# A change to a kernel

A Trainium2 kernel in Tile. Each change is traced through the code before it is run; then its result is given, and at the end why.

## The inputs

From the reference program:

~~~python
D_MODEL = 2048
BATCH = 1
SEQ = 256
DEPTH = 2
N_A = DEPTH // 2
N_B = DEPTH - N_A
MEM_LEN = 256
RET_HEADS = 8
RET_DK = D_MODEL // 16
RET_DV = 2 * RET_DK
RET_CHUNK = 128
RET_THETA_BASE = 10000.0
DIL_CONFIG = ((128, 1), (512, 4), (2048, 16))
DIL_HEADS = 16
DIL_DH = D_MODEL // 16
DIL_BLOCK = 128
MEM_HEADS = 4
MEM_DH = D_MODEL // 8
EPS = 1e-6
RET_QK_W = RET_HEADS * RET_DK
RET_V_W = RET_HEADS * RET_DV
DIL_W = DIL_HEADS * DIL_DH
MEM_W = MEM_HEADS * MEM_DH
MIX_W_A = RET_V_W + MEM_W
MIX_W_B = DIL_W + MEM_W
IN_W_A = 2 * RET_QK_W + 2 * RET_V_W + 2 * MEM_W
IN_W_B = len(DIL_CONFIG) * DIL_W + DIL_W + 2 * MEM_W
KV_W = 2 * len(DIL_CONFIG) * DIL_W
kernel_name = "yoco_retention_dilated_hybrid"
_drawn_inputs = setup_inputs
def setup_inputs(seed: int = 0) -> dict:
    key = jax.random.key(seed)
    ks = jax.random.split(key, 14)
    f32 = jnp.float32
    def w(k, shape, fan_in):
        return jax.random.normal(k, shape, f32) * (fan_in ** -0.5)
    def gain(k, shape):
        return 1.0 + 0.02 * jax.random.normal(k, shape, f32)
    return {
        "x": jax.random.normal(ks[0], (BATCH, SEQ, D_MODEL), f32),
        "mem": jax.random.normal(ks[1], (BATCH, MEM_LEN, D_MODEL), f32),
        "norm_a": gain(ks[2], (N_A, D_MODEL)),
        "w_in_a": w(ks[3], (N_A, D_MODEL, IN_W_A), D_MODEL),
        "w_out_a": w(ks[4], (N_A, MIX_W_A, D_MODEL), MIX_W_A),
        "norm_b": gain(ks[5], (N_B, D_MODEL)),
        "w_in_b": w(ks[6], (N_B, D_MODEL, IN_W_B), D_MODEL),
        "w_out_b": w(ks[7], (N_B, MIX_W_B, D_MODEL), MIX_W_B),
        "w_mem_kv": w(ks[8], (DEPTH, D_MODEL, 2 * MEM_W), D_MODEL),
        "mem_norm_g": gain(ks[9], (D_MODEL,)),
        "kv_norm_g": gain(ks[10], (D_MODEL,)),
        "w_kv": w(ks[11], (D_MODEL, KV_W), D_MODEL),
        "final_norm_g": gain(ks[12], (D_MODEL,)),
    }
def setup_inputs(seed=0):
    import zlib
    import numpy as np
    out = dict(_drawn_inputs(seed))
    spreads = {}
    factors = {'norm_a': 3.069, 'norm_b': 8.0, 'mem_norm_g': 8.0, 'kv_norm_g': 8.0, 'final_norm_g': 2.906}
    for name, (base, spread) in spreads.items():
        noise = np.random.default_rng([zlib.crc32(name.encode()), seed]).standard_normal(out[name].shape)
        drawn = base * np.exp(spread * noise) if base else spread * noise
        out[name] = __import__('jax').numpy.asarray(drawn.astype(out[name].dtype))
    for name, factor in factors.items():
        out[name] = (out[name] * factor).astype(out[name].dtype)
    return out
~~~

## The kernel

This version passes the check below.

~~~python
from collections import deque
from contextlib import ExitStack
import concourse.bass as bass
import concourse.tile as tile
from concourse import mybir
from concourse._compat import with_exitstack
from concourse.masks import make_identity
F32 = mybir.dt.float32
F32R = mybir.dt.float32r
AF = mybir.ActivationFunctionType
ALU = mybir.AluOpType
AX = mybir.AxisListType
P = 128
D = 2048
S = 256
KT = D // P
EPS = 1e-6
ISQ = float(128.0) ** -0.5
AHEAD = 100
RAW = 6
BIG = 30
SPL = 5
@with_exitstack
def yoco_trunk_kernel(
    ctx: ExitStack,
    tc: tile.TileContext,
    x, xt, memt,
    w_ac, w_ar, w_oa, w_b, w_ob, w_mk, w_mv, w_kc, w_vs,
    g_a, g_b, g_mem, g_kv, g_f,
    rope, decay, mask, out,
):
    nc = tc.nc
    pe, act, dve, pool, sp = nc.tensor, nc.scalar, nc.vector, nc.gpsimd, nc.sync
    const = ctx.enter_context(tc.tile_pool(name="const", bufs=1))
    big = ctx.enter_context(tc.tile_pool(name="big", bufs=BIG))
    wraw = ctx.enter_context(tc.tile_pool(name="wraw", bufs=RAW))
    wspl = ctx.enter_context(tc.tile_pool(name="wspl", bufs=SPL))
    tmp = ctx.enter_context(tc.tile_pool(name="tmp", bufs=2))
    small = ctx.enter_context(tc.tile_pool(name="small", bufs=4))
    psum = ctx.enter_context(tc.tile_pool(name="psum", bufs=1, space=bass.MemoryType.PSUM))
    dram = ctx.enter_context(tc.tile_pool(name="dram", bufs=1, space=bass.MemoryType.DRAM))
    turns = {"acc": 0, "att": 0, "spill": 0}
    woven = deque()
    def big_tile(dt=F32):
        return big.tile([P, 4, 256], dt, name="big")
    def big_pair():
        return big_tile(F32R), big_tile(F32R)
    def cols_pair():
        return [big.tile([P, 2, 2, S], F32R, name="big") for _ in range(2)]
    def xh(part, a):
        return part[a // 2][:, a % 2, 0, :]
    def xl(part, a):
        return part[a // 2][:, a % 2, 1, :]
    def xhl(part, a):
        return part[a // 2][:, a % 2].rearrange("p h s -> p (h s)")
    def flat(t):
        return t.rearrange("p a b -> p (a b)")
    def rows(t):
        return flat(t).rearrange("p (t c) -> p t c", t=2)
    def half(t, i):
        return flat(t)[:, i * 512:(i + 1) * 512]
    def two(ps):
        return ps.rearrange("p (a b) -> p a b", a=2)
    def twice(b):
        return b.unsqueeze(1).to_broadcast([P, 2, S])
    def acc_tile(name=None):
        if name is None:
            name = ("acc0", "acc1")[0 if woven else turns["acc"] % 2]
            turns["acc"] += 1
        return psum.tile([P, 2, 2, S], F32, name=name)
    def bank():
        turns["att"] += 1
        if not woven and turns["att"] % 3 == 0:
            return acc_tile("acc2")[:, 0].rearrange("p h s -> p (h s)")
        return psum.tile([P, 512], F32, name="att", bufs=2)
    def split(hi, lo, src):
        act.copy(hi, src)
        dve.tensor_tensor(lo, src, hi.bitcast(F32), ALU.subtract)
    def mm3(o, ah, al, bh, bl, first, last):
        pe.matmul(o, lhsT=ah, rhs=bh, start=first, stop=False, skip_group_check=True)
        pe.matmul(o, lhsT=ah, rhs=bl, start=False, stop=False, skip_group_check=True)
        pe.matmul(o, lhsT=al, rhs=bh, start=False, stop=last, skip_group_check=True)
    pending = deque()
    def step():
        while pending:
            try:
                next(pending[0])
                return
            except StopIteration:
                pending.popleft()
    def drain():
        while pending:
            step()
    def weave(n=1):
        for _ in range(n):
            while woven:
                try:
                    next(woven[0])
                    break
                except StopIteration:
                    woven.popleft()
    gain = const.tile([P, 4, KT], F32, name="gain")
    GA, GB, GM, GK = range(4)
    act.dma_start(out=gain[:, GM, :], in_=g_mem)
    warm = small.tile([P, 2], F32, name="warm", bufs=1)
    dve.memset(warm, 0.0)
    act.activation(warm, warm, AF.Tanh)
    ones = const.tile([P, P], F32, name="ones")
    dve.memset(ones, 1.0)
    warm_ps = bank()
    for _ in range(10):
        pe.matmul(warm_ps[:, 0:P], lhsT=ones, rhs=ones, start=True, stop=True)
    ident = const.tile([P, P], F32, name="ident")
    make_identity(nc, ident)
    mhalf = const.tile([P, 2], F32, name="mhalf")
    dve.memset(mhalf, -0.5)
    for i, g in ((GA, g_a), (GB, g_b), (GK, g_kv)):
        pool.dma_start(out=gain[:, i, :], in_=g)
    rope_t = const.tile([P, 2, S], F32, name="rope_t")
    pool.dma_start(out=rope_t, in_=rope)
    mask_t = const.tile([P, 2, 512], F32, name="mask_t")
    pool.dma_start(out=mask_t, in_=mask)
    class Norm:
        def __init__(self, name):
            self.name = name
            self.n = 0
        def add(self, src):
            for i in range(src.shape[-1] // 512):
                sq = tmp.tile([P, 512], F32, name="sm")
                act.activation(sq, src[:, i * 512:(i + 1) * 512], AF.Square)
                for a in range(2):
                    sv = sq[:, a * S:(a + 1) * S]
                    if self.n == 0:
                        self.sq = const.tile([P, S], F32, name="sqsum")
                        dve.tensor_copy(self.sq, sv)
                    else:
                        dve.tensor_tensor(self.sq, self.sq, sv, ALU.add)
                    self.n += 1
                yield
        def finish(self):
            for _ in range(4):
                yield
            ps = bank()
            for t in range(2):
                pe.matmul(ps[:, t:t + 1], lhsT=self.sq[:, t * P:(t + 1) * P], rhs=ones[:, 0:1],
                          start=(t == 0), stop=(t == 1), skip_group_check=True)
            self.rstd(ps[:, 0:2])
            for _ in range(3):
                yield
            self.spread()
        def rstd(self, ss):
            self.r = const.tile([P, 2], F32, name=f"r_{self.name}")
            dve.tensor_scalar(self.r, ss, 1.0 / D, EPS, ALU.mult, ALU.add)
            pool.tensor_tensor(self.r, self.r, mhalf, ALU.pow)
        def spread(self):
            ps = bank()
            for t in range(2):
                dg = tmp.tile([P, 512], F32, name="p")[:, 0:P]
                dve.tensor_scalar(dg, ident, self.r[:, t:t + 1], None, ALU.mult)
                pe.matmul(ps[:, t * P:(t + 1) * P], lhsT=ones, rhs=dg, start=(t == 0), stop=(t == 1), skip_group_check=True)
            self.b = const.tile([P, S], F32, name="nb", bufs=2)
            act.copy(self.b, ps[:, 0:S])
        def factors(self):
            nm = self.name
            self.bh = const.tile([P, S], F32, name="nbh")
            dve.tensor_scalar(self.bh, self.b, 0.5, None, ALU.mult)
            for f, v in (("hr", 0.5), ("sc", 1.0 / 16.0), ("nsc", -1.0 / 16.0), ("nsd", -ISQ)):
                o = const.tile([P, 2], F32, name=f"{f}_{nm}")
                dve.tensor_scalar(o, self.r, v, None, ALU.mult)
                setattr(self, f, o)
    class SplitCols:
        def __init__(self, src, g):
            self.src, self.g, self.raw, self.parts = src, g, {}, {}
        def load(self, i):
            if i not in self.raw:
                self.raw[i] = big_tile()
                sp.dma_start(out=self.raw[i], in_=self.src[:, i])
            return self.raw[i]
        def halves(self, i):
            if i not in self.parts:
                rv = self.load(i)
                self.parts[i] = part = cols_pair()
                for a in range(4):
                    gs = gain[:, self.g, 4 * i + a:4 * i + a + 1]
                    act.activation(xh(part, a), rv[:, a, :], AF.Copy, scale=gs)
                    dve.scalar_tensor_tensor(xl(part, a), rv[:, a, :], gs, xh(part, a).bitcast(F32), ALU.mult, ALU.subtract)
                    yield
        def __getitem__(self, i):
            for _ in self.halves(i):
                pass
            return self.parts[i]
    class SplitMix:
        def __init__(self):
            self.m, self.parts = {}, {}
        def tile(self, j):
            self.m[j] = big_tile()
            return self.m[j]
        def halves(self, j):
            if j not in self.parts:
                self.parts[j] = part = cols_pair()
                for i in range(2):
                    split(part[i][:, :, 0, :], part[i][:, :, 1, :], self.m[j][:, 2 * i:2 * i + 2, :])
                    yield
        def __getitem__(self, j):
            for _ in self.halves(j):
                pass
            return self.parts[j]
    def split_weights(raw, g, k0, n, wh, wl):
        with tc.high_priority(AHEAD):
            if g is None:
                split(wh, wl, raw)
                return
            w = 1024 // n
            for i in range(n):
                cs = slice(i * w, (i + 1) * w)
                gs = gain[:, g, k0 + i:k0 + i + 1]
                act.activation(wh[:, cs], raw[:, cs], AF.Copy, scale=gs)
                dve.scalar_tensor_tensor(wl[:, cs], raw[:, cs], gs, wh[:, cs].bitcast(F32), ALU.mult, ALU.subtract)
    def weights(src, g, k0, n, keep=False):
        raw = wraw.tile([P, 1024], F32, name="raw")
        sp.dma_start(out=raw, in_=src)
        if keep:
            wh, wl = flat(big_tile(F32R)), flat(big_tile(F32R))
        else:
            wh = wspl.tile([P, 1024], F32R, name="wh")
            wl = wspl.tile([P, 1024], F32R, name="wl")
        split_weights(raw, g, k0, n, wh, wl)
        w = 1024 // n
        return [(wh[:, i * w:(i + 1) * w], wl[:, i * w:(i + 1) * w]) for i in range(n)]
    def dense_cols_first(xs, xsrc, w, evict):
        ps = [acc_tile(), acc_tile()]
        for j in range(4):
            xs.raw[j] = big_tile()
            raw = [wraw.tile([P, 1024], F32, name="raw") for _ in range(2)]
            for a in range(4):
                cs = slice(a * S, (a + 1) * S)
                us = slice((a % 2) * 512, (a % 2) * 512 + 512)
                sp.dma_start(out=xs.raw[j][:, a, :], in_=xsrc[:, j, a, :])
                sp.dma_start(out=raw[a // 2][:, us].rearrange("p (i c) -> p i c", i=2), in_=w[0, :, j, :, cs].rearrange("i p c -> p i c"))
            halves = xs.halves(j)
            for u in range(2):
                wt = wspl.tile([P, 1024], F32R, name="wh")
                lt = wspl.tile([P, 1024], F32R, name="wl")
                for b in range(2):
                    a = 2 * u + b
                    us = slice(b * 512, (b + 1) * 512)
                    next(halves, None)
                    split(wt[:, us], lt[:, us], raw[u][:, us])
                    wh, wl = wt[:, us], lt[:, us]
                    part = xs.parts[j]
                    first, last = j == 0 and a == 0, j == 3 and a == 3
                    for ct in range(4):
                        c2 = slice(ct * P, (ct + 1) * P)
                        o = ps[ct // 2][:, ct % 2]
                        pe.matmul(o.rearrange("p h s -> p (h s)"), lhsT=wh[:, c2], rhs=xhl(part, a),
                                  start=first, stop=False, skip_group_check=True)
                        pe.matmul(o[:, 0, :], lhsT=wl[:, c2], rhs=xh(part, a), start=False, stop=last, skip_group_check=True)
            for _ in halves:
                pass
        for i in range(2):
            evict(i, ps[i])
    def dense_cols(xs, w, c, evict, g=None, name=None):
        for i in range(2):
            if woven and i:
                ps = [psum.tile([P, 512], F32, name="att", bufs=2).rearrange("p (c h s) -> p c h s", c=1, h=2) for _ in range(2)]
                at = [p[:, 0] for p in ps]
            else:
                ps = acc_tile(name if i == 0 else None)
                at = [ps[:, ct] for ct in range(2)]
            for j in range(4):
                part = xs[j]
                for a, (wh, wl) in enumerate(weights(w[c, i, j], g, 4 * j, 4)):
                    first, last = j == 0 and a == 0, j == 3 and a == 3
                    for ct in range(2):
                        cs = slice(ct * P, (ct + 1) * P)
                        pe.matmul(at[ct].rearrange("p h s -> p (h s)"), lhsT=wh[:, cs], rhs=xhl(part, a),
                                  start=first, stop=False, skip_group_check=True)
                        pe.matmul(at[ct][:, 0, :], lhsT=wl[:, cs], rhs=xh(part, a),
                                  start=False, stop=last, skip_group_check=True)
                    if a % 2:
                        step()
                weave((2, 2, 1, 0)[j])
            if woven:
                with tc.high_priority(AHEAD // 2):
                    evict(i, ps)
                weave(3)
            else:
                evict(i, ps)
    def combine(raw, out):
        for jj in range(2):
            x11, x21 = raw[jj][:, :, 0:P], raw[jj][:, :, P:S]
            x12, x22 = raw[jj + 2][:, :, 0:P], raw[jj + 2][:, :, P:S]
            last = {}
            for name, u, v in ((5, x21, x22), (7, x21, x11), (6, x11, 5), (3, x12, 6)):
                d = tmp.tile([P, 4, P], F32, name=("sm", "p")[name % 2 if name != 5 else 0])
                dve.tensor_tensor(d, u, last.get(v) if isinstance(v, int) else v, ALU.subtract)
                last[name] = d
                t = big.tile([P, 2, 4, P], F32R, name="big")
                split(t[:, 0], t[:, 1], d)
                out[name, jj] = t
                yield
    def strassen(parts, comb, w, done, banks=[]):
        if not banks:
            t1, t2 = acc_tile("acc1"), acc_tile("acc2")
            banks.extend(t[:, i].rearrange("p h s -> p (h s)") for t in (t1, t2) for i in range(2))
        def own(kh, t):
            return lambda kt: (xh(parts[2 * kh + kt // 4], kt % 4)[:, t * P:(t + 1) * P], xl(parts[2 * kh + kt // 4], kt % 4)[:, t * P:(t + 1) * P])
        def com(n):
            return lambda kt: (comb[n, kt // 4][:, 0, kt % 4, :], comb[n, kt // 4][:, 1, kt % 4, :])
        def load(q, d):
            t = wraw.tile([P, 1024], F32, name="raw")
            sp.dma_start(out=t, in_=w[q, d])
            return t
        def ahead(f, *args):
            with tc.high_priority(AHEAD):
                f(*args)
        def product(ps, src, x, d, start, stop):
            wh = wspl.tile([P, 1024], F32R, name="wh")
            wl = wspl.tile([P, 1024], F32R, name="wl")
            ahead(split, wh, wl, src)
            for i in range(2):
                h, l = x(2 * d + i)
                cs = slice(i * 512, (i + 1) * 512)
                first, last = start and i == 0, stop and i == 1
                pe.matmul(ps, lhsT=h, rhs=wh[:, cs], start=first, stop=False, skip_group_check=True)
                pe.matmul(ps, lhsT=h, rhs=wl[:, cs], start=False, stop=False, skip_group_check=True)
                pe.matmul(ps, lhsT=l, rhs=wh[:, cs], start=False, stop=last, skip_group_check=True)
        b0, b1, b2, b3 = banks
        banks[:3] = [b2, b0, b1]
        keep = []
        o1, o2 = rows(big_tile()), rows(big_tile())
        for d in range(4):
            w11, w12, w22 = (load(q, d) for q in range(3))
            s1, s2 = flat(big_tile()), flat(big_tile())
            ahead(dve.tensor_tensor, s1, w11, w12, ALU.add)
            ahead(dve.tensor_tensor, w12, w12, w22, ALU.add)
            ahead(dve.tensor_tensor, s2, s1, w22, ALU.add)
            keep.append(s2)
            f, l = d == 0, d == 3
            product(b0, w12, com(7), d, f, l)
            if l:
                with tc.high_priority(2 * AHEAD):
                    c7 = tmp.tile([P, 512], F32, name="p12")
                    act.copy(c7, b0)
            yield
            product(b1, s1, com(5), d, f, l)
            if l:
                with tc.high_priority(2 * AHEAD):
                    c5 = tmp.tile([P, 512], F32, name="p")
                    act.copy(c5, b1)
            yield
            product(b2, w22, com(3), d, f, l)
            yield
            product(b3, w11, own(0, 0), d, f, l)
            if l:
                with tc.high_priority(2 * AHEAD):
                    dve.tensor_tensor(c5, c5, b3, ALU.subtract)
                    dve.tensor_tensor(o1[:, 1, :], b3, c7, ALU.subtract)
                    dve.tensor_tensor(o2[:, 0, :], b2, c5, ALU.add)
                    dve.tensor_tensor(o2[:, 1, :], c7, c5, ALU.add)
            yield
        for d in range(4):
            w21, s2 = load(3, d), keep[d]
            f, l = d == 0, d == 3
            product(b0, s2, com(6), d, f, l)
            if l:
                with tc.high_priority(2 * AHEAD):
                    for o, op in ((o2[:, 0, :], ALU.add), (o2[:, 1, :], ALU.add), (o1[:, 1, :], ALU.subtract)):
                        dve.tensor_tensor(o, o, b0, op)
            yield
            ahead(dve.tensor_tensor, s2, s2, w21, ALU.add)
            product(b1, s2, own(1, 1), d, f, l)
            if l:
                with tc.high_priority(2 * AHEAD):
                    dve.tensor_tensor(o1[:, 1, :], o1[:, 1, :], b1, ALU.add)
            yield
            product(b3, w21, own(1, 0), d, False, l)
            if l:
                with tc.high_priority(2 * AHEAD):
                    act.copy(o1[:, 0, :], b3)
                    done(o1, o2)
            yield
    def dense(xs, w, c, g=None, order=(0, 1, 2, 3), both=None, after=None):
        pt = acc_tile().rearrange("p t h s -> p t (h s)")
        ps = [pt[:, t, :] for t in range(2)]
        n = 4 * len(order)
        k = 0
        late = []
        def row_part(t, part, a, wh, wl, first, last):
            ts = slice(t * P, (t + 1) * P)
            pe.matmul(ps[t], lhsT=xh(part, a)[:, ts], rhs=wh, start=first, stop=False)
            pe.matmul(ps[t], lhsT=xh(part, a)[:, ts], rhs=wl, start=False, stop=False)
            pe.matmul(ps[t], lhsT=xl(part, a)[:, ts], rhs=wh, start=False, stop=last)
        for j in order:
            if len(order) > 4 and j == order[-1]:
                drain()
            part = xs[j]
            for u in range(2):
                keep = both is not None and k >= both
                for a, (wh, wl) in enumerate(weights(w[c, j, u], g, 4 * j + 2 * u, 2, keep), 2 * u):
                    first, last = k == 0, k == n - 1
                    k += 1
                    row_part(0, part, a, wh, wl, first, last)
                    if keep:
                        late.append((1, part, a, wh, wl, first, last))
                    else:
                        row_part(1, part, a, wh, wl, first, last)
                    step()
                    if len(order) > 4 and k % 2 == 0:
                        step()
        if after is not None:
            after(ps[0])
        for args in late:
            row_part(*args)
        return ps
    def fold(out, ps, f=1.0):
        o = two(out)
        parts = [(o[:, c:c + 1], p) for c, p in enumerate(ps)] if isinstance(ps, list) else [(o, ps)]
        for v, p in parts:
            if f == 1.0:
                act.copy(v, p[:, :, 1, :])
                dve.tensor_tensor(v, p[:, :, 0, :], v, ALU.add)
            else:
                act.activation(v, p[:, :, 1, :], AF.Copy, scale=f)
                dve.scalar_tensor_tensor(v, p[:, :, 0, :], f, v, ALU.mult, ALU.add)
    def cols_plain(*job):
        o = big_tile()
        dense_cols(*job[:3], lambda i, ps: fold(half(o, i), ps), *job[3:])
        return o
    def cols_plain2(*job):
        h, l = big_pair()
        def evict(i, ps):
            s_ = tmp.tile([P, 512], F32, name="sm")
            fold(s_, ps)
            split(half(h, i), half(l, i), s_)
        dense_cols(*job[:3], evict, *job[3:])
        return h, l
    def cols_scaled(b, *job, name=None):
        o = big_tile()
        def evict(i, ps):
            fold(half(o, i), ps)
            if b is not None:
                scale_half(o, i, b)
        dense_cols(*job[:3], evict, *job[3:], name=name)
        return o
    def scale_half(o, i, b):
        dve.tensor_tensor(two(half(o, i)), two(half(o, i)), twice(b), ALU.mult)
    def split_big(o):
        h, l = big_pair()
        split(flat(h), flat(l), flat(o))
        return h, l
    def rows_scaled(ps, r):
        o = rows(big_tile())
        for t in range(2):
            act.activation(o[:, t, :], ps[t], AF.Copy, scale=r[:, t:t + 1])
        return o
    def rows_scaled2(ps, r):
        h, l = big_pair()
        h, l = rows(h), rows(l)
        for t in range(2):
            act.activation(h[:, t, :], ps[t], AF.Copy, scale=r[:, t:t + 1])
            dve.scalar_tensor_tensor(l[:, t, :], ps[t], r[:, t:t + 1], h[:, t, :].bitcast(F32), ALU.mult, ALU.subtract)
        return h, l
    def gate_rows(ps, hr):
        o = rows(big_tile())
        for t in range(2):
            act.activation(o[:, t, :], ps[t], AF.Tanh, scale=hr[:, t:t + 1])
            dve.scalar_tensor_tensor(o[:, t, :], o[:, t, :], 1.0, ps[t], ALU.add, ALU.mult)
        return o
    def gate_cols(bh, *job):
        o = big_tile()
        def evict(i, ps):
            hv = half(o, i)
            fold(hv, ps, 0.5 if bh is None else 1.0)
            if bh is not None:
                dve.tensor_tensor(two(hv), two(hv), twice(bh), ALU.mult)
            th = tmp.tile([P, 512], F32, name="sm")
            act.activation(th, hv, AF.Tanh)
            dve.scalar_tensor_tensor(hv, th, 1.0, hv, ALU.add, ALU.mult)
        dense_cols(*job[:3], evict, *job[3:])
        return o
    def rotary(cosr, sinr, *job):
        h, l = big_pair()
        def evict(i, ps):
            z = tmp.tile([P, 512], F32, name="p12")
            fold(z, ps)
            s_ = two(z)
            a = tmp.tile([P, 2, S], F32, name="p")
            b = tmp.tile([P, 2, S], F32, name="sm")
            dve.tensor_tensor(a, s_, twice(cosr), ALU.mult)
            dve.tensor_tensor(b[0:64], s_[64:128], twice(sinr)[64:128], ALU.mult)
            dve.tensor_tensor(b[64:128], s_[0:64], twice(sinr)[0:64], ALU.mult)
            dve.tensor_tensor(flat(a), flat(a), flat(b), ALU.add)
            split(half(h, i), half(l, i), flat(a))
        dense_cols(*job[:3], evict, *job[3:])
        return h, l
    def mem_attention(q, k, v, gt, nrm, m):
        ph, pl = big_pair()
        ps_p = {}
        def scores(t):
            ts = slice(t * P, (t + 1) * P)
            ps = bank()
            for hd in range(2):
                for dt in range(2):
                    i = 2 * hd + dt
                    mm3(ps[:, hd * S:(hd + 1) * S], q[0][:, i, ts], q[1][:, i, ts], k[0][:, i, :], k[1][:, i, :], i == 0, i == 3)
            mx = small.tile([P, 2], F32, name="mx")
            dve.reduce_max(mx, two(ps), AX.X)
            nm = small.tile([P, 2], F32, name="nm")
            dve.tensor_scalar(nm, mx, nrm.nsc[:, t:t + 1], None, ALU.mult)
            p = tmp.tile([P, 512], F32, name="p")
            ls = small.tile([P, 2], F32, name="ls")
            for hd in range(2):
                act.activation(p[:, hd * S:(hd + 1) * S], ps[:, hd * S:(hd + 1) * S], AF.Exp,
                               bias=nm[:, hd:hd + 1], scale=nrm.sc[:, t:t + 1], accum_out=ls[:, hd:hd + 1])
            rl = small.tile([P, 2], F32, name="rl")
            dve.reciprocal(rl, ls)
            for hd in range(2):
                hs = slice(hd * S, (hd + 1) * S)
                dve.tensor_scalar(p[:, hs], p[:, hs], rl[:, hd:hd + 1], None, ALU.mult)
            ps_p[t] = p
        def turn(t):
            pt = bank()
            for i in range(4):
                pe.transpose(pt[:, i * P:(i + 1) * P], ps_p[t][:, i * P:(i + 1) * P], ident)
            pv = pt.rearrange("p (a b) -> p a b", a=4)
            ts = slice(t * P, (t + 1) * P)
            split(ph[:, :, ts], pl[:, :, ts], pv)
        def mixed(hd):
            po = bank()
            for dt in range(2):
                cs = slice(hd * S + dt * P, hd * S + (dt + 1) * P)
                for mt in range(2):
                    mm3(po[:, dt * S:(dt + 1) * S], v[0][:, mt, cs], v[1][:, mt, cs], ph[:, 2 * hd + mt, :], pl[:, 2 * hd + mt, :],
                        dt == 0 and mt == 0, dt == 1 and mt == 1)
            dve.tensor_tensor(half(m, hd), po, half(gt, hd), ALU.mult)
        scores(0)
        yield
        scores(1)
        yield
        yield
        turn(0)
        yield
        turn(1)
        yield
        yield
        mixed(0)
        yield
        mixed(1)
        yield
    def retention(h0, u, q, k, v, gt, hr, m):
        sd, mx = {}, {}
        def scores(i):
            dc = tmp.tile([P, 512], F32, name="sm")
            sp.dma_start(out=dc, in_=decay[h0 + i])
            ps = bank()
            for kt in range(2):
                ks = slice(kt * P, (kt + 1) * P)
                mm3(ps[:, kt * S:(kt + 1) * S], k[0][:, u + i, ks], k[1][:, u + i, ks], q[0][:, u + i, :], q[1][:, u + i, :], kt == 0, kt == 1)
            s = tmp.tile([P, 512], F32, name="p")
            dve.tensor_tensor(s, ps, dc, ALU.mult)
            sh = tmp.tile([P, 2, S], F32R, name="ph")
            sl = tmp.tile([P, 2, S], F32R, name="pl")
            split(flat(sh), flat(sl), s)
            sd[i] = (sh, sl)
        def values(i):
            sh, sl = sd[i]
            es = slice(i * S, (i + 1) * S)
            po = bank()
            for t in range(2):
                ts = slice(t * P, (t + 1) * P)
                for kt in range(2):
                    mm3(po[:, t * S:(t + 1) * S], sh[:, kt, ts], sl[:, kt, ts], v[0][:, kt, es], v[1][:, kt, es],
                        t == 0 and kt == 0, t == 1 and kt == 1)
            sq = small.tile([P, 2], F32, name="sq")
            junk = tmp.tile([P, 512], F32, name="sm")
            for t in range(2):
                act.activation(junk[:, t * S:(t + 1) * S], po[:, t * S:(t + 1) * S], AF.Square, accum_out=sq[:, t:t + 1])
            cf = small.tile([P, 2], F32, name="cf")
            dve.tensor_scalar(cf, sq, 1.0 / 256.0, EPS, ALU.mult, ALU.add)
            pool.tensor_tensor(cf, cf, mhalf[:, 0:2], ALU.pow)
            dve.tensor_tensor(cf, cf, hr, ALU.mult)
            mx[i] = tmp.tile([P, 512], F32, name="p12")
            for t in range(2):
                dve.scalar_tensor_tensor(mx[i][:, t * S:(t + 1) * S], po[:, t * S:(t + 1) * S], cf[:, t:t + 1], gt[:, t, es],
                                         ALU.mult, ALU.mult)
        def turn(i):
            ps = bank()
            for dt in range(2):
                for t in range(2):
                    pe.transpose(ps[:, dt * S + t * P:dt * S + (t + 1) * P], mx[i][:, t * S + dt * P:t * S + (dt + 1) * P], ident)
            act.copy(half(m, i), ps)
        scores(0)
        yield
        scores(1)
        yield
        yield
        values(0)
        yield
        values(1)
        yield
        yield
        turn(0)
        yield
        turn(1)
        yield
    def dilated(q, k, v, gt, nsd, m):
        ps_p, pt_ = {}, {}
        def scores(hd, t):
            ts = slice(t * P, (t + 1) * P)
            ps = bank()
            mm3(ps[:, 0:S], q[0][0][:, hd, ts], q[0][1][:, hd, ts], k[0][0][:, hd, :], k[0][1][:, hd, :], True, False)
            for i in (1, 2):
                pe.matmul(ps[:, P + i * P:2 * P + i * P], lhsT=q[i][:, hd, ts], rhs=k[i][:, hd, ts],
                          start=False, stop=(i == 2), skip_group_check=True)
            sm = tmp.tile([P, 512], F32, name="sm")
            mn = small.tile([P, 1], F32, name="mn")
            dve.tensor_tensor_reduce(out=sm, in0=ps, in1=mask_t[:, t, :], scale=nsd[:, t:t + 1], scalar=3.0e38,
                                     op0=ALU.add, op1=ALU.min, accum_out=mn)
            p = tmp.tile([P, 512], F32, name="p")
            ls = small.tile([P, 1], F32, name="ls1")
            act.activation(p, sm, AF.Exp, bias=mn, scale=-1.0, accum_out=ls)
            rl = small.tile([P, 1], F32, name="rl1")
            dve.reciprocal(rl, ls)
            dve.tensor_scalar(p, p, rl, None, ALU.mult)
            ps_p[hd, t] = p
        def turn(hd, t):
            ts = slice(t * P, (t + 1) * P)
            if t == 0:
                pt_[hd] = (tmp.tile([P, 2, S], F32R, name="ph"), tmp.tile([P, 2, S], F32R, name="pl"),
                           tmp.tile([P, 2, S], F32, name="p12"))
            ph, pl, p12 = pt_[hd]
            pt = bank()
            for i in range(4):
                pe.transpose(pt[:, i * P:(i + 1) * P], ps_p[hd, t][:, i * P:(i + 1) * P], ident)
            pv = pt.rearrange("p (a b) -> p a b", a=4)
            split(ph[:, :, ts], pl[:, :, ts], pv[:, 0:2, :])
            act.copy(p12[:, :, ts], pv[:, 2:4, :])
        def mixed(hd):
            hs = slice(hd * P, (hd + 1) * P)
            ph, pl, p12 = pt_[hd]
            po = bank()[:, 0:S]
            for kt in range(2):
                mm3(po, v[0][0][:, kt, hs], v[0][1][:, kt, hs], ph[:, kt, :], pl[:, kt, :], kt == 0, False)
            for i in (1, 2):
                for t in range(2):
                    ts = slice(t * P, (t + 1) * P)
                    pe.matmul(po[:, ts], lhsT=v[i][:, t, hs], rhs=p12[:, i - 1, ts], start=False, stop=(i == 2 and t == 1),
                              skip_group_check=True)
            dve.tensor_tensor(m[:, hd, :], po, gt[:, hd, :], ALU.mult)
        units = [(hd, t) for hd in range(4) for t in range(2)]
        for n in range(len(units) + 4):
            if n < len(units):
                scores(*units[n])
                yield
            if 0 <= n - 1 < len(units):
                hd, t = units[n - 1]
                turn(hd, t)
                yield
            if n >= 3 and n % 2 == 1 and (n - 3) // 2 < 4:
                mixed((n - 3) // 2)
                yield
    def turn_cols(xr, yt):
        for i in range(2):
            ps = bank()
            for ct in range(2):
                for t in range(2):
                    cs = slice((2 * i + ct) * P, (2 * i + ct + 1) * P)
                    pe.transpose(ps[:, ct * S + t * P:ct * S + (t + 1) * P], xr[:, t, cs], ident)
            act.copy(half(yt, i), ps)
            yield
    class Scaled:
        def __init__(self, g):
            self.g, self.src, self.raw, self.parts, self.gens = g, {}, {}, {}, {}
        def start(self, j):
            self.gens[j] = self.make(j)
            return self.gens[j]
        def make(self, j):
            self.raw[j] = big_tile()
            self.parts[j] = part = cols_pair()
            for i in range(2):
                for a in (2 * i, 2 * i + 1):
                    gs = gain[:, self.g, 4 * j + a:4 * j + a + 1]
                    dve.tensor_scalar(self.raw[j][:, a, :], self.src[j][:, a, :], gs, None, ALU.mult)
                split(part[i][:, :, 0, :], part[i][:, :, 1, :], self.raw[j][:, 2 * i:2 * i + 2, :])
                yield
        def __getitem__(self, j):
            for _ in self.gens[j]:
                pass
            return self.parts[j]
    def spill(t):
        d = dram.tile([P, 1024], F32, name=f"spill{turns['spill']}")
        turns["spill"] += 1
        pool.dma_start(out=d, in_=t)
        return d
    def fetch(d):
        t = big_tile()
        pool.dma_start(out=flat(t), in_=d)
        return t
    n_m, n_x = Norm("m"), Norm("x")
    ms = SplitCols(memt, GM)
    xs = SplitCols(xt, GA)
    def stats_m():
        for i in range(4):
            yield from n_m.add(flat(ms.raw[i]))
        yield from n_m.finish()
        yield
        for i in range(2):
            scale_half(mk0, i, n_m.b)
            yield
        mk_a.append(split_big(mk0))
        yield
    def stats_x():
        for i in range(4):
            yield from n_x.add(flat(xs.raw[i]))
        yield from n_x.finish()
        yield
        n_x.factors()
        dve.tensor_tensor(cosr, cosr, n_x.b, ALU.mult)
        dve.tensor_tensor(sinr, sinr, n_x.b, ALU.mult)
        yield
        for i in range(4):
            yield from xs.halves(i)
    mk_a = []
    cosr, sinr = rope_t[:, 0, :], rope_t[:, 1, :]
    mk0 = big_tile()
    dense_cols_first(ms, memt, w_mk[0, 0:1], lambda i, ps: fold(half(mk0, i), ps))
    pending.append(stats_m())
    mk1 = cols_scaled(None, ms, w_mk[0], 1, name="acc2")
    drain()
    for i in range(2):
        scale_half(mk1, i, n_m.b)
    mk_a.append(split_big(mk1))
    def load_x():
        for i in range(4):
            xs.load(i)
            for _ in range(4):
                yield
    pending.append(load_x())
    pending.append(stats_x())
    mv_a = [rows_scaled2(dense(ms, w_mv[0], c), n_m.r) for c in range(2)]
    drain()
    mix = SplitMix()
    for c in range(2):
        mq = cols_plain2(xs, w_ac, 4 + c)
        gm = gate_cols(n_x.bh, xs, w_ac, 6 + c)
        pending.append(mem_attention(mq, mk_a[c], mv_a[c], gm, n_x, mix.tile(4 + c)))
        pending.append(mix.halves(4 + c))
    for hg in range(2):
        qT = rotary(cosr, sinr, xs, w_ac, hg)
        kT = rotary(cosr, sinr, xs, w_ac, 2 + hg)
        for u in range(2):
            m = 2 * hg + u
            v = rows_scaled2(dense(xs, w_ar, m), n_x.r)
            gt = gate_rows(dense(xs, w_ar, 4 + m), n_x.hr)
            pending.append(retention(2 * m, 2 * u, qT, kT, v, gt, n_x.hr, mix.tile(m)))
            pending.append(mix.halves(m))
    x1, x1d = [], []
    yk, yb = Scaled(GK), Scaled(GB)
    ms2 = SplitCols(memt, GM)
    part = const.tile([P, 2, 4], F32, name="part")
    ORDER = (4, 5, 0, 1, 2, 3)
    for c in range(4):
        xr = rows(big_tile())
        sp.dma_start(out=xr, in_=x[:, :, c * 512:(c + 1) * 512])
        if c > 1:
            pending.append(ms2.halves(2 * c - 4))
            pending.append(ms2.halves(2 * c - 3))
        ps = dense(mix, w_oa, c, order=ORDER)
        for t in range(2):
            dve.tensor_tensor(xr[:, t, :], xr[:, t, :], ps[t], ALU.add)
            junk = tmp.tile([P, 512], F32, name="sm")
            act.activation(junk, xr[:, t, :], AF.Square, accum_out=part[:, t, c:c + 1])
        x1d.append(spill(xr.rearrange("p t c -> p (t c)")))
        x1.append(xr)
    n_y = Norm("y")
    for f, v in (("sc", 1.0 / 16.0), ("nsc", -1.0 / 16.0), ("nsd", -ISQ)):
        o = const.tile([P, 2], F32, name=f"{f}_y")
        dve.memset(o, v)
        setattr(n_y, f, o)
    comb = {}
    def make_y():
        ss = small.tile([P, 2], F32, name="ss")
        dve.tensor_reduce(ss, part, AX.X, ALU.add)
        n_y.rstd(ss)
        yield
        for c in range(4):
            for t in range(2):
                act.activation(x1[c][:, t, :], x1[c][:, t, :], AF.Copy, scale=n_y.r[:, t:t + 1])
            yield
            yk.src[c] = yb.src[c] = big_tile()
            yield from turn_cols(x1[c], yk.src[c])
            yield from yk.start(c)
    pending.append(make_y())
    mk_b = [spill(flat(cols_scaled(n_m.b, ms2, w_mk[1], c))) for c in range(2)]
    mv_b = [spill(rows_scaled(dense(ms2, w_mv[1], c), n_m.r).rearrange("p t c -> p (t c)")) for c in range(2)]
    drain()
    kd, vd = {}, {}
    def done(p):
        def f(o1, o2):
            for n, o in ((2 * p, o1), (2 * p + 1, o2)):
                vd[n // 4, n % 4] = spill(o.rearrange("p t c -> p (t c)"))
        return f
    pending.append(combine(yk.raw, comb))
    for i in range(3):
        for hg in range(4):
            kd[i, hg] = spill(flat(cols_plain(yk, w_kc, 4 * i + hg)))
            if not kd.keys() - {(0, 0)}:
                drain()
                for p in range(6):
                    woven.append(strassen(yk, comb, w_vs[p], done(p)))
    while woven:
        weave()
    mkb2, mvb2 = {}, {}
    def split_big_rows(o):
        h, l = big_pair()
        split(flat(h), flat(l), flat(o))
        return rows(h), rows(l)
    def split_kv(c):
        mkb2[c] = split_big(fetch(mk_b[c]))
        yield
        mvb2[c] = split_big_rows(fetch(mv_b[c]))
        yield
    for j in range(4):
        pending.append(yb.start(j))
    mix = SplitMix()
    for c in range(2):
        pending.append(split_kv(c))
        mq = cols_plain2(yb, w_b, 16 + c)
        drain()
        gm = gate_cols(None, yb, w_b, 18 + c)
        pending.append(mem_attention(mq, mkb2[c], mvb2[c], gm, n_y, mix.tile(4 + c)))
    for hg in range(4):
        q, k, v = [], [], []
        for i in range(3):
            q.append((cols_plain2 if i == 0 else cols_plain)(yb, w_b, 4 * i + hg))
            kk = fetch(kd[i, hg])
            k.append(split_big(kk) if i == 0 else kk)
            vv = fetch(vd[i, hg])
            v.append(split_big_rows(vv) if i == 0 else rows(vv))
        if hg == 3:
            pending.append(mix.halves(4))
            pending.append(mix.halves(5))
        gt = gate_cols(None, yb, w_b, 12 + hg)
        pending.append(dilated(q, k, v, gt, n_y.nsd, mix.tile(hg)))
    x1 = [rows(fetch(d)) for d in x1d]
    part2 = const.tile([P, 2, 4], F32, name="part")
    def finish_chunk(c, t, ps):
        y = x1[c][:, t, :]
        dve.tensor_tensor(y, y, ps, ALU.add)
        junk = tmp.tile([P, 512], F32, name="sm")
        act.activation(junk, y, AF.Square, accum_out=part2[:, t, c:c + 1])
    def gain_chunk(c, t, gf):
        y = x1[c][:, t, :]
        dve.tensor_tensor(y, y, gf, ALU.mult)
    def finish_rows(t, gf):
        ss = small.tile([P, 1], F32, name="ss1")
        dve.tensor_reduce(ss, part2[:, t, :], AX.X, ALU.add)
        r = small.tile([P, 1], F32, name="rf")
        dve.tensor_scalar(r, ss, 1.0 / D, EPS, ALU.mult, ALU.add)
        pool.tensor_tensor(r, r, mhalf[:, 0:1], ALU.pow)
        gain_chunk(3, t, gf)
        for c in range(4):
            y = x1[c][:, t, :]
            if c % 2:
                act.activation(y, y, AF.Copy, scale=r)
            else:
                dve.tensor_scalar(y, y, r, None, ALU.mult)
            sp.dma_start(out=out[:, t, c * 512:(c + 1) * 512], in_=y)
    for c in range(4):
        gf = tmp.tile([P, 512], F32, name="p12")
        sp.dma_start(out=gf, in_=g_f[0:1, c * 512:(c + 1) * 512].broadcast_to([P, 512]))
        if c < 3:
            ps = dense(mix, w_ob, c, order=ORDER)
            for t in range(2):
                finish_chunk(c, t, ps[t])
                gain_chunk(c, t, gf)
        else:
            def first_half(ps0):
                finish_chunk(3, 0, ps0)
                finish_rows(0, gf)
            ps = dense(mix, w_ob, c, order=ORDER, both=12, after=first_half)
            finish_chunk(3, 1, ps[1])
            finish_rows(1, gf)
def _perm(np):
    t = np.arange(S)
    p = (t % 4) * 64 + ((t // 4) % 4) * 16 + t // 16
    order = np.empty(S, np.int64)
    order[p] = t
    return order
def _tables(np):
    f = np.float32
    t = _perm(np)
    inv = (f(1.0) / (f(10000.0) ** np.linspace(0.0, 1.0, 64, dtype=f))).astype(f)
    ang = t.astype(f)[:, None] * inv[None, :]
    c, s = np.cos(ang).T.astype(f), np.sin(ang).T.astype(f)
    rope = np.empty((P, 2, S), f)
    rope[:64, 0], rope[64:, 0] = c, c
    rope[:64, 1], rope[64:, 1] = s, -s
    rel = t[None, :] - t[:, None]
    lg = np.log1p(-(f(2.0) ** (f(-5.0) - np.arange(8, dtype=f)))).astype(np.float64)
    dec = np.where(rel >= 0, np.exp(np.maximum(rel, 0)[None] * lg[:, None, None]), 0.0) * 128.0 ** -0.5
    decay = dec.astype(f).reshape(8, 2, P, S).transpose(0, 2, 1, 3)
    d = t[:, None] - t[None, :]
    ok = [(d >= 0) & (d <= 128)] + [(d >= 0) & (d % n == 0) for n in (4, 16)]
    mask = np.empty((P, 2, 512), f)
    for tt in range(2):
        r = slice(tt * P, (tt + 1) * P)
        mask[:, tt, 0:256] = np.where(ok[0][r], 0.0, -1e30)
        for i in (1, 2):
            mask[:, tt, P + i * P:2 * P + i * P] = np.where(ok[i][r, r], 0.0, -1e30)
    return rope, np.ascontiguousarray(decay), mask
_ORDER = ["x", "xt", "memt", "w_ac", "w_ar", "w_oa", "w_b", "w_ob", "w_mk", "w_mv", "w_kc", "w_vs",
          "g_a", "g_b", "g_mem", "g_kv", "g_f", "rope", "decay", "mask"]
def kernel(x, mem, norm_a, w_in_a, w_out_a, norm_b, w_in_b, w_out_b, w_mem_kv, mem_norm_g, kv_norm_g, w_kv, final_norm_g):
    import numpy as np
    import concourse.bacc as bacc
    from concourse.bass_utils import run_bass_kernel_spmd
    order = _perm(np)
    def cat(w, *spans):
        w = np.asarray(w)
        return np.concatenate([w[:, a:b] for a, b in spans], axis=1)
    def rblocks(w):
        w = np.asarray(w)
        k, c = w.shape
        return w.reshape(k // 512, 2, 2, P, c // 512, 512).transpose(4, 0, 1, 3, 2, 5).reshape(c // 512, k // 512, 2, P, 1024)
    def sblocks(w):
        w = np.asarray(w)
        k, c = w.shape
        w = w.reshape(2, k // 512, 2, P, c // 1024, 2, 512).transpose(4, 0, 5, 1, 3, 2, 6)
        return np.stack([w[:, 0, 0], w[:, 0, 1], w[:, 1, 1], w[:, 1, 0]], axis=1).reshape(c // 1024, 4, k // 512, P, 1024)
    def cblocks(w):
        w = np.asarray(w)
        k, c = w.shape
        return w.reshape(k // 512, 4, P, c // 512, 2, S).transpose(3, 4, 0, 2, 1, 5).reshape(c // 512, 2, k // 512, P, 1024)
    def token_rows(a):
        return a.reshape(2, P, D).transpose(1, 0, 2)
    def token_cols(a):
        return a.T.reshape(4, 4, P, S).transpose(2, 0, 1, 3)
    def col_gain(g):
        return np.asarray(g).reshape(KT, P).T
    xp, mp = np.asarray(x)[0][order], np.asarray(mem)[0]
    rope, decay, mask = _tables(np)
    data = {
        "x": token_rows(xp), "xt": token_cols(xp), "memt": token_cols(mp),
        "w_ac": cblocks(cat(w_in_a[0], (0, 2048), (6144, 8192))), "w_ar": rblocks(cat(w_in_a[0], (2048, 6144))),
        "w_oa": rblocks(w_out_a[0]), "w_b": cblocks(w_in_b[0]), "w_ob": rblocks(w_out_b[0]),
        "w_mk": np.stack([cblocks(cat(w_mem_kv[i], (0, 1024))) for i in range(2)]),
        "w_mv": np.stack([rblocks(cat(w_mem_kv[i], (1024, 2048))) for i in range(2)]),
        "w_kc": cblocks(cat(w_kv, (0, 2048), (4096, 6144), (8192, 10240))),
        "w_vs": sblocks(cat(w_kv, (2048, 4096), (6144, 8192), (10240, 12288))),
        "g_a": col_gain(norm_a[0]), "g_b": col_gain(norm_b[0]), "g_mem": col_gain(mem_norm_g), "g_kv": col_gain(kv_norm_g),
        "g_f": np.asarray(final_norm_g).reshape(1, D), "rope": rope, "decay": decay, "mask": mask,
    }
    nc = bacc.Bacc("TRN2", target_bir_lowering=False, num_devices=1, dynamic_dma_scratch_size=4096)
    arrays, args = {}, []
    for name in _ORDER:
        a = np.ascontiguousarray(data[name])
        arrays[f"in_{name}_dram"] = a
        args.append(nc.dram_tensor(f"in_{name}_dram", a.shape, mybir.dt.from_np(a.dtype), kind="ExternalInput").ap())
    args.append(nc.dram_tensor("out_0_dram", (P, 2, D), F32, kind="ExternalOutput").ap())
    with tile.TileContext(nc) as tc:
        yoco_trunk_kernel(tc, *args)
    r = run_bass_kernel_spmd(nc, [arrays], core_ids=[0])
    got = r.results[0]["out_0_dram"].transpose(1, 0, 2).reshape(S, D)
    res = np.empty_like(got)
    res[order] = got
    return res[None]
~~~

## The check

Each version is built for the chip and then run in the instruction-level simulator with its race detector on. The run must end, and the outputs must be finite and agree with the reference within bounds. A version can fail by a data race, a semaphore race, a deadlock, NaN or inf, wrong values, a read of memory that it has not written, or a refusal by the build. The simulator fills memory that was never written with NaN and refuses most reads of bytes that still belong to an earlier tile. Tile gives a tile its slot at its first write; tiles of one tag take their slots in the order in which the code first writes them, while other ready work may be reordered; a deadlock over slots is found when the kernel is built.

## Change 1, to the kernel above

~~~diff
--- before.py
+++ after.py
@@ -25,7 +25,7 @@
     ctx: ExitStack,
     tc: tile.TileContext,
     x, xt, memt,
-    w_ac, w_ar, w_oa, w_b, w_ob, w_mk, w_mv, w_kc, w_vs,
+    w_ac, w_ar, w_oa, w_b, w_ob, w_mk, w_mv, w_kc, w_vs, w_qs,
     g_a, g_b, g_mem, g_kv, g_f,
     rope, decay, mask, out,
 ):
@@ -41,6 +41,8 @@
     dram = ctx.enter_context(tc.tile_pool(name="dram", bufs=1, space=bass.MemoryType.DRAM))
     turns = {"acc": 0, "att": 0, "spill": 0}
     woven = deque()
+    banks = []
+    often = [False]
     def big_tile(dt=F32):
         return big.tile([P, 4, 256], dt, name="big")
     def big_pair():
@@ -277,7 +279,7 @@
                                   start=first, stop=False, skip_group_check=True)
                         pe.matmul(at[ct][:, 0, :], lhsT=wl[:, cs], rhs=xh(part, a),
                                   start=False, stop=last, skip_group_check=True)
-                    if a % 2:
+                    if a % 2 or often[0] and a:
                         step()
                 weave((2, 2, 1, 0)[j])
             if woven:
@@ -299,7 +301,7 @@
                 split(t[:, 0], t[:, 1], d)
                 out[name, jj] = t
                 yield
-    def strassen(parts, comb, w, done, banks=[]):
+    def strassen(parts, comb, w, done):
         if not banks:
             t1, t2 = acc_tile("acc1"), acc_tile("acc2")
             banks.extend(t[:, i].rearrange("p h s -> p (h s)") for t in (t1, t2) for i in range(2))
@@ -734,8 +736,7 @@
     def load_x():
         for i in range(4):
             xs.load(i)
-            for _ in range(4):
-                yield
+            yield
     pending.append(load_x())
     pending.append(stats_x())
     mv_a = [rows_scaled2(dense(ms, w_mv[0], c), n_m.r) for c in range(2)]
@@ -811,6 +812,31 @@
                     woven.append(strassen(yk, comb, w_vs[p], done(p)))
     while woven:
         weave()
+    banks.clear()
+    qd = {}
+    def turn_out(o, hg):
+        t = big_tile()
+        yield from turn_cols(o, t)
+        qd[1, hg] = spill(flat(t))
+    def done_q(p):
+        def f(o1, o2):
+            for n, o in enumerate((o1, o2)):
+                turns_q.append(turn_out(o, 2 * p + n))
+        return f
+    combq, turns_q = {}, []
+    for j in range(4):
+        pending.append(yb.start(j))
+    pending.append(combine(yb.raw, combq))
+    for hg in range(4):
+        qd[0, hg] = spill(flat(cols_plain(yb, w_b, hg)))
+        if hg == 0:
+            drain()
+            for p in range(2):
+                woven.append(strassen(yb, combq, w_qs[p], done_q(p)))
+    while woven:
+        weave()
+    banks.clear()
+    pending.extend(turns_q)
     mkb2, mvb2 = {}, {}
     def split_big_rows(o):
         h, l = big_pair()
@@ -821,28 +847,36 @@
         yield
         mvb2[c] = split_big_rows(fetch(mv_b[c]))
         yield
-    for j in range(4):
-        pending.append(yb.start(j))
     mix = SplitMix()
     for c in range(2):
         pending.append(split_kv(c))
-        mq = cols_plain2(yb, w_b, 16 + c)
+        mq = cols_plain2(yb, w_b, 12 + c)
         drain()
-        gm = gate_cols(None, yb, w_b, 18 + c)
+        gm = gate_cols(None, yb, w_b, 14 + c)
         pending.append(mem_attention(mq, mkb2[c], mvb2[c], gm, n_y, mix.tile(4 + c)))
+    def dil_job(hg, own):
+        got = [fetch(d) for d in (qd[0, hg], kd[0, hg], vd[0, hg])]
+        for _ in range(3):
+            yield
+        q, k, v = [split_big(got[0])], [split_big(got[1])], [split_big_rows(got[2])]
+        del got[:]
+        yield
+        q.append(fetch(qd[1, hg]))
+        for i in (1, 2):
+            k.append(fetch(kd[i, hg]))
+            v.append(rows(fetch(vd[i, hg])))
+        for _ in range(3):
+            yield
+        q.append(own[0])
+        yield from dilated(q, k, v, own[1], n_y.nsd, mix.tile(hg))
+    often[0] = True
     for hg in range(4):
-        q, k, v = [], [], []
-        for i in range(3):
-            q.append((cols_plain2 if i == 0 else cols_plain)(yb, w_b, 4 * i + hg))
-            kk = fetch(kd[i, hg])
-            k.append(split_big(kk) if i == 0 else kk)
-            vv = fetch(vd[i, hg])
-            v.append(split_big_rows(vv) if i == 0 else rows(vv))
+        own = [cols_plain(yb, w_b, 4 + hg)]
         if hg == 3:
             pending.append(mix.halves(4))
             pending.append(mix.halves(5))
-        gt = gate_cols(None, yb, w_b, 12 + hg)
-        pending.append(dilated(q, k, v, gt, n_y.nsd, mix.tile(hg)))
+        own.append(gate_cols(None, yb, w_b, 8 + hg))
+        pending.append(dil_job(hg, own))
     x1 = [rows(fetch(d)) for d in x1d]
     part2 = const.tile([P, 2, 4], F32, name="part")
     def finish_chunk(c, t, ps):
@@ -910,7 +944,7 @@
         for i in (1, 2):
             mask[:, tt, P + i * P:2 * P + i * P] = np.where(ok[i][r, r], 0.0, -1e30)
     return rope, np.ascontiguousarray(decay), mask
-_ORDER = ["x", "xt", "memt", "w_ac", "w_ar", "w_oa", "w_b", "w_ob", "w_mk", "w_mv", "w_kc", "w_vs",
+_ORDER = ["x", "xt", "memt", "w_ac", "w_ar", "w_oa", "w_b", "w_ob", "w_mk", "w_mv", "w_kc", "w_vs", "w_qs",
           "g_a", "g_b", "g_mem", "g_kv", "g_f", "rope", "decay", "mask"]
 def kernel(x, mem, norm_a, w_in_a, w_out_a, norm_b, w_in_b, w_out_b, w_mem_kv, mem_norm_g, kv_norm_g, w_kv, final_norm_g):
     import numpy as np
@@ -944,7 +978,7 @@
     data = {
         "x": token_rows(xp), "xt": token_cols(xp), "memt": token_cols(mp),
         "w_ac": cblocks(cat(w_in_a[0], (0, 2048), (6144, 8192))), "w_ar": rblocks(cat(w_in_a[0], (2048, 6144))),
-        "w_oa": rblocks(w_out_a[0]), "w_b": cblocks(w_in_b[0]), "w_ob": rblocks(w_out_b[0]),
+        "w_oa": rblocks(w_out_a[0]), "w_b": cblocks(cat(w_in_b[0], (0, 2048), (4096, 10240))), "w_qs": sblocks(cat(w_in_b[0], (2048, 4096))), "w_ob": rblocks(w_out_b[0]),
         "w_mk": np.stack([cblocks(cat(w_mem_kv[i], (0, 1024))) for i in range(2)]),
         "w_mv": np.stack([rblocks(cat(w_mem_kv[i], (1024, 2048))) for i in range(2)]),
         "w_kc": cblocks(cat(w_kv, (0, 2048), (4096, 6144), (8192, 10240))),
~~~

### Trace

1. Hunks in diff order.
 - New argument `w_qs`.
 - Function-level `banks` and `often`.
 - An extra `step()` condition in `dense_cols`.
 - `strassen` loses its `banks=[]` default.
 - `load_x` yields once per tile instead of four times.
 - A query phase follows the V phase: `yb.start`, `combine(yb.raw, combq)`, four spilled `cols_plain`, two `strassen` runs, `turn_out`. It touches tags `big`, `raw`, `wh`/`wl`, `sm`, `p`, `p12`, PSUM `acc0`-`acc2` and `att`, and eight new spills.
 - The `w_b` block numbers change, and `dil_job` replaces eager loading.
 - On the host, `w_b` loses columns 2048..4096, which go to `w_qs`.

2. Names and shapes. `_ORDER` puts `w_qs` directly after `w_vs`, as the signature does. `sblocks` of 2048 columns gives (2, 4, 4, 128, 1024). `strassen` reads `w[q, d]` with q up to 3, d up to 3, and p is 0 or 1, so all reads are in bounds.

3. Does each `w_b` block still hold the columns its reader wants? `IN_W_B` is 6144+2048+2048 = 10240. After the cut, 512-wide blocks 0-3 are q0, 4-7 q2, 8-11 the gate, 12-13 memory query, 14-15 memory gate. The code uses `hg`, `4 + hg`, `8 + hg`, `12 + c`, `14 + c`. All five match.

4. Is the layout of q1 right? `done_q(p)` numbers o1 as 2p and o2 as 2p+1, the order in which `sblocks` splits 1024 columns into two 512s, and the order that `done` uses for V. The outputs are token rows `[P, 2, 512]`. `turn_cols` transposes columns `(2*i+ct)*P` into offset `ct*S + t*P` of `half(t, i)`, so `t[:, a, s]` holds channel a*128+p of token s. That is what `q[i][:, hd, ts]` expects, and its dtype is F32, as `k[1]` is.

5. Who writes `yb.raw` and `yb.parts` before `combine` and `strassen` read them? For hg = 0, `yb[j]` exhausts each generator. Those same objects in `pending` then raise StopIteration and are popped. `combine` looks up `raw[jj]` only when it runs, behind the four starts. The steps of the hg = 0 column finish its 8 yields, and `drain()` guarantees it, before either `strassen` is queued. The source tiles in `yb.src` were written in `make_y`.

6. PSUM banks. After V, `banks` still points into old `acc1`/`acc2` tiles, while hg = 0 runs unwoven and may take a new `acc1`. Would a product write an old tile? `banks.clear()` precedes it, and `if not banks` is tested at the first `next`, so new tiles are taken. While woven, `acc_tile()` gives only `acc0` and `bank()` only `att`. Each strassen has 16+12 = 28 yields, 56 for both. Three woven columns weave 2*(5+3) = 16 each, 48; `while woven: weave()` does the rest. The final `done_q` therefore runs before `pending.extend(turns_q)`, so all four turns are listed.

7. Big slots in the query phase (30). Parts 8, `combq` 8, `keep` 4, `s1` 1, `o1`/`o2` 2, first run's outputs 2, column output 1: 26. In tmp, c5 and c7 share `p` and `p12` with nobody, because `pending` is empty. Afterwards the four outputs plus parts 8, mq 2 and the turned tile make 15.

8. Are `qd`, `kd` and `vd` filled before `dil_job` fetches? `turn_out` sits in `pending` ahead of `split_kv(0)`, and `drain()` after mq empties it, so `qd[1, 0..3]` exist. Each spill is a uniquely named DRAM tile, which Tile orders against its fetch. `own[1]` is appended before the job is queued.

9. Does each job finish before its mix is read? Steps per `dense_cols` are now 3*4*2 = 24, so 48 per hg. A job has 3+1+3+20 = 27 yields. hg = 0 absorbs `mem_attention`'s 8; hg = 1, 2, 3 absorb jobs 0, 1, 2. At hg = 3 job 2 makes 24 steps under q2, then 3 under the gate; the 4 yields of `mix.halves(4)` and `(5)` follow, 31 of 48. Job 3 runs in `dense(mix, w_ob, 0)`: 30 steps by the end of j = 2, then `drain()` before j = 3 is read. `mix.tile(3)` is called inside the job, so `m[3]` exists by then.

10. Big slots in the hg loop. A job holds q 4, k 4, v 4, gate 1 = 13. At hg = 3: parts 8, m4 and m5 2, m0 and m1 2, m2 1, job 13, new q2 and gate 2 = 28. In the first output projection: `x1` 4, split mixes 4 and 5 4, splits of 0 and 1 4, m2 and its split 3, job 13, m3 1 = 29. Under 30, with one to spare. At the job's start `got` is 3 tiles before the other ten exist, so that point is lower. The kept weights of c = 3 come after job 3 has ended.

11. `p12` has 2 slots, yet `gf` occupies one across `dense` c = 0 while job 3 keeps two `p12` tiles in `turn`. Does it block for ever? `turn(1, 0)`'s copy into its `p12` needs the slot of head 0, freed by `mixed(0)`. `mixed(0)` reads only head 0's tiles and needs one PSUM bank besides the one that the waiting turn holds; two `att` slots plus `acc2` supply it. The mixed work is ready and may go ahead of the blocked copy. The old code had hg = 3's `dilated` overlapping `gf` identically, so the diff adds no new cycle.

12. `load_x`. The 32 steps under mv now reach `xs.halves` earlier: 4 loads, 17 statistics yields, then about 11 halves. Live: memory parts 8, `mk_a` 4, raw 4, x parts 6, mv results 4 = 26. `sqsum` has one slot, but the memory norm's last read is traced before. `n_x.b` exists before the rotary tables are scaled, and `drain()` still follows.

13. Accuracy. q1 now comes from the seven-product form with high/low splits that V already uses. The score error grows by a small factor. The printed bound is not given, but nothing suggests a large deviation.

14. Weighing: no misplaced column, unwritten name or slot overrun was found. The riskiest access is job 3 overlapping the output projection at 29 of 30 slots with its late `mix.tile(hg)`; `drain()` before `order[-1]` closes the read, and the count closes the space. The forecast is a pass, with a slot deadlock as the residual risk.

Verdict before the run: it passes the check (chance of passing: 83 in 100).

### Result

The version passed the check. It also gave the right result on a Trainium2 chip.

## Why change 1 passed

A near version deadlocked:

~~~text
DeadlockException: Deadlock detected!
Tile big_13555 (needed by I-13556, InstDMACopy from kernel.py::699) is waiting for a slot of tag 'big' (without tag= or offset=, a tile's tag is its name) of pool 'big' (bufs=30); all of that tag's slots are held by big_10568, big_10569, big_10593, big_10594, big_10626, big_10627, big_10659, big_10660, big_12553, big_13039, big_13042, big_13043, big_13048, big_13049, big_13054, big_13055, big_13058, big_13060, big_13062, big_13064, big_13341, big_13343, big_13345, big_13537, big_13538, big_13543, big_13544, big_13549, big_13550, big_13553.
[cut]
~~~

From that version to this one:

~~~diff
--- before.py
+++ after.py
@@ -43,4 +43,5 @@
     woven = deque()
     banks = []
+    often = [False]
     def big_tile(dt=F32):
         return big.tile([P, 4, 256], dt, name="big")
@@ -279,5 +280,5 @@
                         pe.matmul(at[ct][:, 0, :], lhsT=wl[:, cs], rhs=xh(part, a),
                                   start=False, stop=last, skip_group_check=True)
-                    if a % 2:
+                    if a % 2 or often[0] and a:
                         step()
                 weave((2, 2, 1, 0)[j])
@@ -854,21 +855,27 @@
         gm = gate_cols(None, yb, w_b, 14 + c)
         pending.append(mem_attention(mq, mkb2[c], mvb2[c], gm, n_y, mix.tile(4 + c)))
+    def dil_job(hg, own):
+        got = [fetch(d) for d in (qd[0, hg], kd[0, hg], vd[0, hg])]
+        for _ in range(3):
+            yield
+        q, k, v = [split_big(got[0])], [split_big(got[1])], [split_big_rows(got[2])]
+        del got[:]
+        yield
+        q.append(fetch(qd[1, hg]))
+        for i in (1, 2):
+            k.append(fetch(kd[i, hg]))
+            v.append(rows(fetch(vd[i, hg])))
+        for _ in range(3):
+            yield
+        q.append(own[0])
+        yield from dilated(q, k, v, own[1], n_y.nsd, mix.tile(hg))
+    often[0] = True
     for hg in range(4):
-        q, k, v = [], [], []
-        for i in range(3):
-            if i < 2:
-                qq = fetch(qd[i, hg])
-                q.append(split_big(qq) if i == 0 else qq)
-            else:
-                q.append(cols_plain(yb, w_b, 4 + hg))
-            kk = fetch(kd[i, hg])
-            k.append(split_big(kk) if i == 0 else kk)
-            vv = fetch(vd[i, hg])
-            v.append(split_big_rows(vv) if i == 0 else rows(vv))
+        own = [cols_plain(yb, w_b, 4 + hg)]
         if hg == 3:
             pending.append(mix.halves(4))
             pending.append(mix.halves(5))
-        gt = gate_cols(None, yb, w_b, 8 + hg)
-        pending.append(dilated(q, k, v, gt, n_y.nsd, mix.tile(hg)))
+        own.append(gate_cols(None, yb, w_b, 8 + hg))
+        pending.append(dil_job(hg, own))
     x1 = [rows(fetch(d)) for d in x1d]
     part2 = const.tile([P, 2, 4], F32, name="part")
~~~

The fragile place is the 30-slot `big` tag in the `hg` loop. Memory mixes 4 and 5 stay until `mix.halves` at hg = 3, `yb` parts hold 8, and one head group's operands hold 13 (q 4, k 4, v 4, gate 1).

The near version fetched the next group's operands for i = 0 and 1 in the loop body, before any `step()` had advanced the queued `dilated`. The message fits hg = 1: 8 parts, likely the two memory mixes (big_12553, big_13039), group 0's 13 (big_13042 to big_13345) and 7 new tiles, three split pairs plus q1. That is 30. big_13555, needed by an `InstDMACopy`, is likely k1. Tiles of a tag are first written in code order. The reads that free group 0 come later in the code, and `mixed`, which must run for them to finish, first writes m0, itself a `big` tile behind big_13555, so the wait never ends.

Here `yield from dilated(q, k, v, own[1], n_y.nsd, mix.tile(hg))` sits in the same generator as the fetches. `pending` is first in, first out, so a group fetches only after the group before it has issued. Only `own` overlaps: at most 8 + 2 + 13 + m0 + 2 = 26 at hg = 1.

In the kernel before change 1, the q0 and q1 projections ran 16 steps each between fetches, draining the 20-yield job.

The deciding rule comes from the message and the stated slot order.

The trace in hindsight. The forecast was right. Steps 9 and 10 decided it: job lengths against steps, then peaks of 28 and 29 under 30, which recount correctly. Neither names the reason only one group is live: the fetches sit inside the queued generator.

One step is false. Step 10: "before the other ten exist". When the job starts, q2 and the gate of its 13 are already written, so eleven follow. Its conclusion stands.

The pass settles the slot doubts of steps 7, 10, 11 and 12 and the accuracy doubt of step 13, which rested on bounds not printed.

To carry over. When a change removes work that stepped a queued job, count the slots the job still holds at each tile first written before its next step. Moving the new fetches into the queued generator keeps two groups from being live together.
